# A change to a kernel

A Trainium2 kernel in raw Bass. Each change is traced through the code before it is run; then its result is given, and at the end why.

## The inputs

From the reference program:

~~~python
D_MODEL = 1024
BATCH = 1
SEQ = 512
DEPTH = 1
DEC_BATCH = 8
DEC_SEQ = 4
PAST_LEN = 1024
PAGE_SIZE = 128
HEAD_DIM = 64
N_Q_HEADS = 8
N_KV_HEADS = 2
Q_PER_KV = N_Q_HEADS // N_KV_HEADS
WINDOW = 128
ATTN_BLOCK = 128
ATTN_WIDTH = N_Q_HEADS * HEAD_DIM
KV_WIDTH = N_KV_HEADS * HEAD_DIM
CONV_WIDTH = D_MODEL // 4
CONV_K = 3
N_MEM = 256
N_MEM_HEADS = 4
MEM_WIDTH = N_MEM_HEADS * HEAD_DIM
MIX_WIDTH = ATTN_WIDTH + CONV_WIDTH + MEM_WIDTH
IN_WIDTH = ATTN_WIDTH + 2 * KV_WIDTH + 3 * CONV_WIDTH + MEM_WIDTH
N_EXPERTS = 32
TOP_K = 4
D_FF = D_MODEL
SWIGLU_LIMIT = 7.0
SWIGLU_ALPHA = 1.702
MOE_BLOCK = 128
EPS = 1e-5
ATTN_SCALE = HEAD_DIM ** -0.5
kernel_name = "hybrid_swa_shortconv_memxattn_moe_step"
_drawn_inputs = setup_inputs
def setup_inputs(seed: int = 0) -> dict:
    key = jax.random.key(seed)
    ks = jax.random.split(key, 24)
    f32 = jnp.float32
    win_len = min(WINDOW, PAST_LEN)
    def nrm(k, shape, scale):
        return jax.random.normal(k, shape, f32) * scale
    return {
        'x_prompt': nrm(ks[0], (BATCH, SEQ, D_MODEL), 1.0),
        'x_sample': nrm(ks[1], (DEC_BATCH, DEC_SEQ, D_MODEL), 1.0),
        'mem_prompt': nrm(ks[2], (BATCH, N_MEM, D_MODEL), 1.0),
        'cache_win_k': nrm(ks[3], (DEPTH, DEC_BATCH, win_len, N_KV_HEADS, HEAD_DIM), 1.0),
        'cache_win_v': nrm(ks[4], (DEPTH, DEC_BATCH, win_len, N_KV_HEADS, HEAD_DIM), 1.0),
        'state_conv': nrm(ks[5], (DEPTH, DEC_BATCH, CONV_K - 1, CONV_WIDTH), 1.0),
        'cache_mem_k': nrm(ks[6], (DEPTH, DEC_BATCH, N_MEM, N_MEM_HEADS, HEAD_DIM), 1.0),
        'cache_mem_v': nrm(ks[7], (DEPTH, DEC_BATCH, N_MEM, N_MEM_HEADS, HEAD_DIM), 1.0),
        'g_attn_norm': 1.0 + nrm(ks[8], (DEPTH, D_MODEL), 0.01),
        'w_in': nrm(ks[9], (DEPTH, D_MODEL, IN_WIDTH), D_MODEL ** -0.5),
        'conv_w': nrm(ks[10], (DEPTH, CONV_K, CONV_WIDTH), CONV_K ** -0.5),
        'attn_sinks': nrm(ks[11], (DEPTH, N_Q_HEADS), 0.5),
        'g_mem_norm': 1.0 + nrm(ks[12], (DEPTH, D_MODEL), 0.01),
        'w_mem_kv': nrm(ks[13], (DEPTH, D_MODEL, 2 * MEM_WIDTH), D_MODEL ** -0.5),
        'g_mix_out': 1.0 + nrm(ks[14], (DEPTH, MIX_WIDTH), 0.01),
        'w_out': nrm(ks[15], (DEPTH, MIX_WIDTH, D_MODEL), MIX_WIDTH ** -0.5),
        'g_ffn_norm': 1.0 + nrm(ks[16], (DEPTH, D_MODEL), 0.01),
        'w_router': nrm(ks[17], (DEPTH, D_MODEL, N_EXPERTS), D_MODEL ** -0.5),
        'b_router': nrm(ks[18], (DEPTH, N_EXPERTS), 0.01),
        'w_gate_up': nrm(ks[19], (DEPTH, N_EXPERTS, D_MODEL, 2 * D_FF), D_MODEL ** -0.5),
        'b_gate_up': nrm(ks[20], (DEPTH, N_EXPERTS, 2 * D_FF), 0.01),
        'w_down': nrm(ks[21], (DEPTH, N_EXPERTS, D_FF, D_MODEL), D_FF ** -0.5),
        'b_down': nrm(ks[22], (DEPTH, N_EXPERTS, D_MODEL), 0.01),
        'g_final': 1.0 + nrm(ks[23], (D_MODEL,), 0.01),
    }
def setup_inputs(seed=0):
    import zlib
    import numpy as np
    out = dict(_drawn_inputs(seed))
    spreads = {}
    factors = {'g_mem_norm': 2.885, 'b_gate_up': 8.0, 'b_down': 8.0, 'g_final': 5.795}
    for name, (base, spread) in spreads.items():
        noise = np.random.default_rng([zlib.crc32(name.encode()), seed]).standard_normal(out[name].shape)
        drawn = base * np.exp(spread * noise) if base else spread * noise
        out[name] = __import__('jax').numpy.asarray(drawn.astype(out[name].dtype))
    for name, factor in factors.items():
        out[name] = (out[name] * factor).astype(out[name].dtype)
    return out
~~~

## The kernel

This version passes the check below. Parts that the changes do not touch are left out, as marked.

~~~python
from contextlib import ExitStack
import numpy as np
import concourse.bass as bass
from concourse import mybir
F32 = mybir.dt.float32
F32R = mybir.dt.float32r
I32 = mybir.dt.int32
U32 = mybir.dt.uint32
ALU = mybir.AluOpType
ACT = mybir.ActivationFunctionType
AX = mybir.AxisListType
P = 128
D = 1024
KD = D // P
NPR, NB, TS = 512, 8, 4
NSM = NB * TS
NT = NPR + NSM
NTT = 5
# ... lines 19 to 21 left out
NE, TOPK = 32, 4
LIMIT, ALPHA = 7.0, 1.702
# ... lines 24 to 26 left out
HALF = NT // 2
BIG = -1e30
CAP = 104
EXTRA = 20
UB = 4
NCH = 6
CHW = 4096
HALVES = 2 * NCH
# ... lines 35 to 41 stand in the diff
assert EXTRA >= (NT * TOPK) // CAP
# ... lines 43 to 50 stand in the diff
def constants():
    c = np.zeros((P, NCONST), np.float32)
    p = np.arange(P)
    def put(name, v):
        c[:, slice(*_C[name])] = v
    put("ident", np.eye(P))
    put("tri", p[:, None] < p[None, :])
    put("ones", 1.0)
    dist = (P + p)[:, None] - np.arange(256)[None, :]
    put("dist", np.where((dist >= 0) & (dist < WIN), -dist, BIG))
    sb = np.zeros((P, 2, 160), np.float32)
    for r in range(2):
        for row in range(P):
            b, head, t = 4 * r + row // 32, (row // 4) % 8, row % 4
            slope = 2.0 ** -(head + 1)
            dc = WIN + t - np.arange(WIN)
            sb[row, r, :WIN] = np.where(dc < WIN, -slope * dc / SCALE, BIG)
            for j in range(NSM):
                ok = j // TS == b and j % TS <= t
# ... lines 70 to 83 stand in the diff
          g_final,
          y_prompt, y_sample, o_wkp, o_wvp, o_convp, o_mkp, o_mvp, o_wks, o_wvs, o_convs):
    ctx = ExitStack()
    with ctx:
# ... lines 88 to 94 stand in the diff
        def sem(name):
            if name not in sems:
                sems[name] = ctx.enter_context(nc.semaphore(name))
            return sems[name]
        with nc.sbuf_tensor("ring", [P, NBUF * CHW], F32) as ring:
# ... lines 100 to 104 left out
        with nc.sbuf_tensor("area", [P, 8192 + 13 * NT], F32) as area:
            pass
        area_r = sb("area_r", 8192 + 13 * NT, F32R)
        cst = sb("cst", _C["sbias"][0])
        vecs = sb("vecs", 62)
        bias_r = sb("bias_r", 3 * D, F32R)
        pick_r = sb("pick_r", 2 * CAP, F32R)
# ... lines 112 to 117 left out
        eid_i = sb("eid_i", EXTRA + 1, I32)
        idx_i = sb("idx_i", UB, I32)
        def c_(name, rows=P):
# ... lines 121 to 126 stand in the diff
            ap = t[:, off:off + n]
            if len(shape) == 1:
                return ap
            return ap.rearrange(f"p ({names}) -> p {names}", **{f"d{i}": s for i, s in enumerate(shape)})
        xrow = view(area, 0, [NTT, D])
        memrow = view(area, NTT * D, [2, D])
        junk = view(area, 7 * D, [D])
        wo = view(area, 0, [KD, D])
        zT = view(area, 8192, [13, NT])
# ... lines 136 to 139 left out
        xT0 = view(ring, wi_off - KD * NT, [KD, NT])
        wm = view(ring, wi_off - KD * NT - KD * 512, [KD, 512])
        S_OFF = wi_off - KD * NT - 6144
# ... lines 143 to 155 left out
        sq = view(ring, END - 8 * NT, [8, NT])
        h_off = END - 8 * NT - 8192
        xr = view(ring, h_off, [2, D])
        hrow = view(ring, h_off + 2048, [2, D])
        hnr = view(ring, h_off + 4096, [2, D])
        hnT = view(ring, h_off + 6144, [2, KD, P])
        junk_h = view(ring, 4 * CHW, [D])
        gffn = view(ring, 4 * CHW + D, [D])
        assert h_off >= 4 * CHW + 2 * D
        a = [0]
        def moe_buf(shape):
            v = view(area, a[0], shape)
            a[0] += int(np.prod(shape))
            return v
        xg = moe_buf([2, D])
        xH, xL, aH, aL = (view(area_r, a[0] + i * KD * CAP, [KD, CAP]) for i in range(4))
        a[0] += 4 * KD * CAP
        gt = moe_buf([2, 512])
# ... lines 174 to 189 stand in the diff
        R_OFF = NCH * CHW + (HBUF - 1) * HW
        hot4 = view(ring, R_OFF, [NTT, TOPK, NE])
        chosen = view(ring, R_OFF + 640, [NTT + 1, NE])
# ... lines 193 to 196 left out
        assert a[0] <= 8192 + 13 * NT, a[0]
        assert 2 * D + 3 * nbig + 12 * NTT * NE <= 8448
        yf = view(ring, 2 * CHW, [NTT, D])
        jf = view(ring, 2 * CHW + NTT * D, [D])
        gfin = view(ring, 2 * CHW + (NTT + 1) * D, [D])
# ... lines 202 to 204 left out
        sbias = view(ring, CHW + 2816, [2, 160])
        assert CHW + 2816 + 320 <= S_OFF
        bias_raw = view(ring, 0, [3 * D])
# ... lines 208 to 221 left out
        banks = [psum[:, i * 512:(i + 1) * 512] for i in range(8)]
        def wait(eng, name, value):
            if not isinstance(value, int) or value > 0:
                eng.wait_ge(sem(name), value)
# ... lines 226 to 234 left out
        UNITS = [("swa", n, 8, 256 if n else P) for n in range(4)] + \
# ... lines 236 to 241 left out
        def s_view(i):
            kind, n, nh, w = UNITS[i]
            return Sb[:, i % 2, 0:nh * w].rearrange("p (h k) -> p h k", h=nh)
        def s_psum(i):
            kind, n, nh, w = UNITS[i]
# ... lines 247 to 254 left out
        def raw_w(t, part=0, parts=1):
            n = HW // parts
            return view(raw_b[t // 2], (t % 2) * HW + part * n, [n])
        def low_w(t, part=0, parts=1):
            n = HW // parts
            return view(low_b[t // 2], (t % 2) * HW + part * n, [n])
        def high_w(t, part=0, parts=1):
            n = HW // parts
            return view(high_b[t % HBUF], part * n, [n])
        @block.sync
        def _(sp):
# ... lines 266 to 307 left out
            sp.dma_start(gffn, g_ffn.broadcast_to([P, D])).then_inc(sem("ld_gffn"), 16)
            for q in range(4):
                load_chunk(0, q)
            for j in range(NTT):
# ... lines 312 to 314 left out
                sp.dma_start(y_tbl[j * P:j * P + ROWS[j], :], hrow[0:ROWS[j], j % 2, :]).then_inc(sem(f"st_h{j % 2}"), 16)
# ... lines 316 to 326 left out
            def refill(n, q, expert):
                sp.wait_ge(sem("w_used"), n * HALVES + (2 * q + 2 - HALVES))
# ... lines 329 to 337 left out
            assert 2 * AHEAD > LEAD
# ... lines 339 to 341 left out
            with sp.If(flag > 0):
                with sp.Fori(0, EXTRA // UB) as it:
                    for u in range(UB):
                        e = sp.value_load(eid_i[0:1, bass.ds(it * UB + u, 1)], min_val=0, max_val=NE - 1)
                        for q in range(AHEAD, NCH):
                            refill(it * UB + (NE + u), q, e)
                        e = sp.value_load(eid_i[0:1, bass.ds(it * UB + (u + 1), 1)], min_val=0, max_val=NE - 1)
                        for q in range(AHEAD):
                            refill(it * UB + (NE + u + 1), q, e)
            last = flag * EXTRA + NE
            sp.wait_ge(sem("scattered"), last * 16)
            for j in range(NTT):
                sp.dma_start(yf[0:ROWS[j], j, :], y_tbl[j * P:j * P + ROWS[j], :]).then_inc(sem(f"ld_y{j}"), 16)
# ... lines 355 to 358 left out
            sp.wait_ge(sem("st_y"), 16 * NTT)
        @block.gpsimd
# ... lines 361 to 369 stand in the diff
                nc.gpsimd.tensor_tensor(rs7[0:n, r:r + 1], ms7[0:n, r:r + 1], mh[0:n, 0:1], ALU.pow).then_inc(sem("rs_ready"), 1)
            for i, (kind, n, nh, w) in enumerate(UNITS):
                s = s_view(i)
                pool.wait_ge(sem("rinv_ready"), i + 1)
                ri = rinv[:, 8 * (i % 2):8 * (i % 2) + nh].rearrange("p (h o) -> p h o", o=1).broadcast_to([P, nh, w])
                nc.gpsimd.tensor_tensor(s, s, ri, ALU.mult).then_inc(sem("p_ready"), 1)
            pool.wait_ge(sem("ss3_ready"), 1)
            nc.gpsimd.tensor_tensor(rs3, ss3, mh[:, 0:15], ALU.pow).then_inc(sem("rs3_ready"), 1)
            for j in range(NTT):
                pool.wait_ge(sem("ssh_ready"), j + 1)
                nc.gpsimd.tensor_tensor(rsh[0:ROWS[j], j:j + 1], ssh[0:ROWS[j], j:j + 1], mh[0:ROWS[j], 0:1],
# ... lines 381 to 389 stand in the diff
            bound = pool.alloc_register("bound")
            none = pool.value_load(eid_i[0:1, EXTRA:EXTRA + 1], min_val=0, max_val=0)
            def gather(n, k):
                pool.wait_ge(sem("idx_ready"), n + 1)
                pool.reg_add(bound, none, NT - 1)
                nc.gpsimd.indirect_dma_start(
                    xg[0:CAP, k % 2, :], None, hn_tbl[:, :],
                    bass.IndirectOffsetOnAxis(ap=idx_i[0:CAP, k % UB:k % UB + 1].bitcast(U32), axis=0),
                    bounds_check=bound, oob_is_err=False).then_inc(sem("gathered"), 16)
# ... lines 399 to 421 stand in the diff
                expert(u, u)
            with pool.Fori(1, NE // UB) as it:
                for u in range(UB):
                    expert(it * UB + u, u)
            with pool.If(flag > 0):
                with pool.Fori(0, EXTRA // UB) as it:
                    for u in range(UB):
                        expert(it * UB + (NE + u), u)
            last = flag * EXTRA + NE
# ... lines 431 to 436 left out
        def _(ac):
            ac.dma_start(cst[:, :], const_dram[:, 0:_C["sbias"][0]]).then_inc(sem("ld_cst"), 16)
            ac.dma_start(vecs[:, :], vectors).then_inc(sem("ld_vec"), 16)
            for r in range(7):
# ... lines 441 to 445 left out
                wait(ac, "ss_ready", r)
                nc.scalar.activation(junk[0:n], ap, ACT.Square, accum_out=ss7[0:n, r:r + 1]).then_inc(sem("ss_ready"), 1)
            ac.dma_start(sink[:, 0:8], attn_sinks[0:1, :].broadcast_to([P, 8])).then_inc(sem("ld_sm"), 16)
            ac.dma_start(brt[:, :], b_router[0:1, :].broadcast_to([P, NE])).then_inc(sem("ld_sm"), 16)
# ... lines 450 to 452 left out
            ac.dma_start(sbias, const_dram[:, _C["sbias"][0]:NCONST].rearrange("p (r k) -> p r k", r=2)).then_inc(sem("ld_sb"), 16)
# ... lines 454 to 461 left out
            def z_odd(i):
                ac.wait_ge(sem("z_pe"), 2 * i + 2)
                bank = (2 * i + 1) % 8 if 2 * i < NZ1 else 7
                nc.scalar.copy(zT[:, Z_ORDER[i], HALF:NT], banks[bank][:, 0:HALF]).then_inc(sem("z_act"), 1)
# ... lines 466 to 471 left out
            def softmax_exp(i):
                kind, n, nh, w = UNITS[i]
# ... lines 474 to 484 left out
            def move_out(i):
                kind, n, nh, w = UNITS[i]
# ... lines 487 to 524 left out
            for i in range(NU):
# ... lines 526 to 530 left out
                if i == 4:
                    ac.wait_ge(sem("ld_b"), 32)
                    nc.scalar.copy(bias_r[0:2 * NE, :], bias_raw[0:2 * NE]).then_inc(sem("bias_high"), 1)
# ... lines 534 to 544 left out
            for j in range(NTT):
# ... lines 546 to 549 left out
                wait(ac, "ssh_raw", j)
# ... lines 551 to 556 left out
            def high_part(n, t):
                ac.wait_ge(sem(f"chunk{t // 2}"), n * 16 + 16)
                wait(ac, "w_used", n * HALVES + (t - HBUF + 1))
                nc.scalar.copy(high_w(t), raw_w(t)).then_inc(sem("w_high"), 1)
            def y_rows(n, k):
                ac.wait_ge(sem("w_used"), n * HALVES)
                wait(ac, "scattered", n * 16 - 32)
                for half in range(2):
# ... lines 565 to 573 stand in the diff
            def x_high(n):
                for half in range(2):
                    ac.wait_ge(sem("xg_pe"), n * 2 + (half + 1))
                    nc.scalar.copy(xH[:, 4 * half:4 * half + 4, :], split(banks[half][:, 0:4 * CAP], 4)).then_inc(sem("x_high"), 1)
            def expert(n, k):
                for t in range(HALVES):
# ... lines 580 to 587 left out
                    high_part(n + (t + LEAD) // HALVES, (t + LEAD) % HALVES)
# ... lines 589 to 593 left out
            for t in range(LEAD):
# ... lines 595 to 606 left out
            ac.dma_start(gfin, g_final.rearrange("(a n) -> a n", a=1).broadcast_to([P, D])).then_inc(sem("ld_gf"), 16)
            for j in range(NTT):
                n = ROWS[j]
                ac.wait_ge(sem(f"ld_y{j}"), 16)
                wait(ac, "ssf_raw", j)
# ... lines 612 to 615 left out
        def _(dv):
            chain = [0]
            def link(ins):
                chain[0] += 1
                ins.then_inc(sem("dve_chain"), 1)
                dv.wait_ge(sem("dve_chain"), chain[0])
# ... lines 622 to 626 left out
            def ms(r):
                n = row_tile(r)[1]
                dv.wait_ge(sem("ss_ready"), r + 1)
                v.tensor_scalar(ms7[0:n, r:r + 1], ss7[0:n, r:r + 1], 1.0 / D, EPS, ALU.mult, ALU.add).then_inc(sem("ms_ready"), 1)
            def norm(r):
                ap, n = row_tile(r)
                dv.wait_ge(sem("rs_ready"), r + 1)
                v.tensor_scalar(ap, ap, rs7[0:n, r:r + 1], None, ALU.mult).then_inc(sem("xn_ready"), 1)
            def rows_T(r):
                n = row_tile(r)[1]
                for half in range(2):
# ... lines 638 to 642 left out
                    v.tensor_tensor(dst, src, g, ALU.mult).then_inc(sem("xT_ready"), 1)
# ... lines 644 to 651 left out
            link(v.tensor_tensor(selt, sink[:, 0:8], c_("sel"), ALU.mult))
# ... lines 653 to 668 left out
            def scores(i):
                kind, n, nh, w = UNITS[i]
# ... lines 671 to 684 left out
                if kind in ("swa", "sswa"):
# ... lines 686 to 688 left out
                    v.tensor_tensor(sarg[:, par:par + nh], negm[:, par:par + nh], sink[:, sk], ALU.add).then_inc(sem("negm_ready"), 1)
                else:
                    v.tensor_scalar(negm[:, par:par + nh], mx[:, 0:nh], -SCALE, None, ALU.mult).then_inc(sem("negm_ready"), 1)
            def denominators(i):
                kind, n, nh, w = UNITS[i]
# ... lines 694 to 714 left out
            def conv_gate(c):
                v.tensor_tensor(zT[:, 4 + c, :], zT[:, 4 + c, :], zT[:, 11 + c, :], ALU.mult).then_inc(sem("conv_done"), 1)
# ... lines 717 to 729 left out
            for i in range(NU):
# ... lines 731 to 749 left out
                if i == 7:
                    dv.wait_ge(sem("bias_high"), 1)
                    v.tensor_tensor(bias_r[NE:2 * NE, :], bias_raw[NE:2 * NE], bias_r[NE:2 * NE, :], ALU.subtract).then_inc(sem("bias_low"), 1)
# ... lines 753 to 760 left out
            for t in range(8):
                dv.wait_ge(sem("sq_ready"), t + 1)
                v.tensor_scalar(zT[:, t, :], zT[:, t, :], vecs[:, G_MIX + t:G_MIX + t + 1], None, ALU.mult).then_inc(sem("mix_ready"), 1)
# ... lines 764 to 780 left out
            def h_rows(j):
# ... lines 782 to 785 left out
                for half in range(2):
                    cols = slice(half * 512, (half + 1) * 512)
                    for part in range(3):
                        dv.wait_ge(sem("h_pe"), j * 6 + half * 3 + part + 1)
# ... lines 790 to 796 left out
            def h_norm(j):
# ... lines 798 to 801 left out
                v.tensor_scalar(ssh[0:n, j:j + 1], ssh[0:n, j:j + 1], 1.0 / D, EPS, ALU.mult, ALU.add).then_inc(sem("ssh_ready"), 1)
# ... lines 803 to 805 left out
                v.scalar_tensor_tensor(out=hnr[0:n, par, :], in0=hrow[0:n, par, :], scalar=rsh[0:n, j:j + 1], in1=gffn[0:n],
                                       op0=ALU.mult, op1=ALU.mult).then_inc(sem("hn_ready"), 1)
            def logits(j):
                n, par = ROWS[j], j % 2
                dv.wait_ge(sem("lg_pe"), j + 1)
                v.tensor_tensor(lg[0:n, j, :], banks[6][0:n, 0:NE], brt[0:n, :], ALU.add).then_inc(sem("lg_ready"), 1)
            m_ = chosen[:, 0:NTT, :]
            def choose(j):
                link(v.max(top[:, j, :], lg[:, j, :]))
                link(v.max_index(tid[:, j, :], top[:, j, :], lg[:, j, :]))
                v.tensor_tensor(lm[:, j, :], lg[:, j, :], top[:, j, 0:1].broadcast_to([P, NE]), ALU.subtract).then_inc(sem("lgm_ready"), 1)
                link(v.tensor_copy(tidf[:, j, :], tid[:, j, 0:TOPK]))
                for k in range(TOPK):
                    last = v.tensor_scalar(hot4[:, j, k, :], c_("iota"), tidf[:, j, k:k + 1], c_("valid")[:, j:j + 1],
                                           ALU.is_equal, ALU.mult)
                link(last)
                v.tensor_reduce(m_[:, j, :], hot4[:, j].rearrange("p k e -> p e k"), AX.X, ALU.add).then_inc(sem("m_ready"), 1)
# ... lines 823 to 831 left out
                    choose(j - 1)
            logits(NTT - 1)
# ... lines 834 to 843 stand in the diff
            link(v.tensor_tensor(gx, gx, m_, ALU.mult))
            gs = wk[:, 6, 0:NTT].rearrange("p (j o) -> p j o", o=1)
            link(v.tensor_reduce(gs, gx, AX.X, ALU.add))
            link(v.tensor_tensor(gs, gs, c_("valid").rearrange("p (j o) -> p j o", o=1), ALU.mult))
            inv = wk[:, 7, 0:NTT].rearrange("p (j o) -> p j o", o=1)
            link(v.tensor_scalar(inv, c_("valid").rearrange("p (j o) -> p j o", o=1), -1.0, 1.0, ALU.mult, ALU.add))
            link(v.tensor_tensor(gs, gs, inv, ALU.add))
            link(v.reciprocal(inv, gs))
            link(v.memset(gate, 0.0))
            link(v.memset(posm, -1.0))
# ... lines 854 to 859 stand in the diff
            link(v.scalar_tensor_tensor(out=pt, in0=pos, scalar=1.0, in1=m_, op0=ALU.add, op1=ALU.mult))
# ... lines 861 to 869 stand in the diff
            link(v.tensor_copy(cnt, banks[0][:, 160:192]))
            link(v.tensor_reduce(wk[:, 9, 0:1], cnt, AX.X, ALU.max))
# ... lines 872 to 874 left out
            with dv.If(flag > 0):
# ... lines 876 to 878 left out
                for b in range(2, BLOCKS):
                    link(v.scalar_tensor_tensor(out=nb, in0=cnt, scalar=b * CAP + 0.5, in1=nb, op0=ALU.is_gt, op1=ALU.add))
                src, dst = ci, t0
                link(v.tensor_copy(ci, nb))
                for s in (1, 2, 4, 8, 16):
                    link(v.tensor_copy(dst[:, 0:s], src[:, 0:s]))
                    link(v.tensor_tensor(dst[:, s:NE], src[:, s:NE], src[:, 0:NE - s], ALU.add))
                    src, dst = dst, src
                inc = src
                link(v.tensor_tensor(cx, inc, nb, ALU.subtract))
                sel, tmp, shf = (b[:, 0:EXTRA * NE].rearrange("p (i e) -> p i e", e=NE) for b in (big1, big2, big3))
                for i in range(EXTRA):
                    bi = c_("blk")[:, i:i + 1]
                    link(v.tensor_scalar(tmp[:, i, :], inc, bi, None, ALU.is_gt))
                    link(v.tensor_scalar(sel[:, i, :], cx, bi, None, ALU.is_le))
                    link(v.tensor_scalar(shf[:, i, :], cx, bi, float(-CAP), ALU.subtract, ALU.mult))
                link(v.tensor_tensor(sel, sel, tmp, ALU.mult))
                link(v.tensor_scalar(shf, shf, float(CAP), None, ALU.add))
                one = wk[:, 7, 0:EXTRA]
                link(v.tensor_reduce(one, sel, AX.X, ALU.add))
                link(v.tensor_scalar(one, one, -1.0, None, ALU.add))
                for j in range(NTT):
                    pj, gj = posm[:, j, NE:NE + EXTRA], gate[:, j, NE:NE + EXTRA]
                    pe_ = posm[:, j:j + 1, 0:NE].broadcast_to([P, EXTRA, NE])
                    link(v.tensor_tensor(tmp, pe_, shf, ALU.subtract))
                    link(v.tensor_tensor(tmp, tmp, sel, ALU.mult))
                    link(v.tensor_reduce(pj, tmp, AX.X, ALU.add))
                    link(v.tensor_tensor(pj, pj, one, ALU.add))
                    link(v.tensor_tensor(tmp, gate[:, j:j + 1, 0:NE].broadcast_to([P, EXTRA, NE]), sel, ALU.mult))
                    link(v.tensor_reduce(gj, tmp, AX.X, ALU.add))
                for i in range(EXTRA):
                    link(v.tensor_tensor(tmp[:, i, :], sel[:, i, :], c_("iota"), ALU.mult))
                link(v.tensor_reduce(one, tmp, AX.X, ALU.add))
# ... lines 912 to 917 stand in the diff
            dv.wait_ge(sem("dve_chain"), chain[0])
            v.memset(mx, 0.0).then_inc(sem("route_ready"), 1)
# ... lines 920 to 933 stand in the diff
                    dv.wait_ge(sem("x_high"), n * 2 + (half + 1))
                    v.tensor_tensor(xL[:, hs, :], split(banks[half][:, 0:4 * CAP], 4), xH[:, hs, :], ALU.subtract).then_inc(sem("x_low"), 1)
            def act_low(n, fh):
                hs = slice(fh * 4, fh * 4 + 4)
# ... lines 938 to 976 stand in the diff
                low_part(0, t)
            x_low(0)
# ... lines 979 to 983 left out
            with dv.If(flag > 0):
                with dv.Fori(0, EXTRA // UB) as it:
# ... lines 986 to 988 left out
            for j in range(NTT):
                n = ROWS[j]
                dv.wait_ge(sem("ssf_raw"), j + 1)
                v.tensor_scalar(ssf[0:n, j:j + 1], ssf[0:n, j:j + 1], 1.0 / D, EPS, ALU.mult, ALU.add).then_inc(sem("ssf_ready"), 1)
                dv.wait_ge(sem("rsf_ready"), j + 1)
                v.scalar_tensor_tensor(out=yf[0:n, j, :], in0=yf[0:n, j, :], scalar=rsf[0:n, j:j + 1], in1=gfin[0:n],
                                       op0=ALU.mult, op1=ALU.mult).then_inc(sem("yf_ready"), 1)
        @block.tensor
        def _(pe):
            mm, tr = nc.tensor.matmul, nc.tensor.transpose
# ... lines 999 to 1052 left out
            def scores(i):
                kind, n, nh, w = UNITS[i]
# ... lines 1055 to 1087 left out
            def outputs(i):
                kind, n, nh, w = UNITS[i]
# ... lines 1090 to 1215 left out
            for j in range(NTT):
                n = ROWS[j]
                for half in range(2):
# ... lines 1219 to 1223 left out
                    for part, tiles in enumerate(PARTS):
                        if j >= 1:
                            pe.wait_ge(sem("h_ready"), 2 * j - 1 + half)
                        for t in tiles:
                            if j == 0 and half == 0:
                                pe.wait_ge(sem("mix_ready"), t + 1)
                            last = mm(banks[half * 3 + part][0:n, :], zT[:, t, j * P:j * P + n], wo[:, t, half * 512:(half + 1) * 512],
# ... lines 1231 to 1237 left out
            mm(split(banks[0][:, 0:(NTT + 1) * NE], NTT + 1), c_("tri"), chosen, start=True, stop=False, skip_group_check=True)
            for i in range(NTT):
                last = mm(split(banks[0][:, (i + 1) * NE:(NTT + 1) * NE], NTT - i), c_("ones"),
                          chosen[:, i:i + 1, :].broadcast_to([P, NTT - i, NE]), start=False, stop=(i == NTT - 1), skip_group_check=True)
# ... lines 1242 to 1285 stand in the diff
                        kk = (t % 2) * 4 + i
                        last = products(bank, xH[:, kk, :], xL[:, kk, :], wh[:, i, :], wl[:, i, :], kk == KD - 1)
                    last.then_inc(sem("w_used"), 1)
                    if t == 1:
                        info(n + 1, k + 1)
                    if t == 5:
# ... lines 1292 to 1298 stand in the diff
                        pe.wait_ge(sem("act_low"), n * 2 + (f0 // 4 + 1))
                    split_done(n, t)
                    wh, wl = split(high_w(t), 2), split(low_w(t), 2)
                    for i in range(2):
                        for dh in range(2):
                            cols = slice(dh * 512, (dh + 1) * 512)
                            last = products(banks[4 + dh][0:CAP, :], aH[:, f0 + i, :], aL[:, f0 + i, :], wh[:, i, cols], wl[:, i, cols],
                                            f0 + i == KD - 1)
                        if t == 9 and i == 0:
                            act_rows(n, 1)
# ... lines 1309 to 1314 stand in the diff
            x_rows(0, 0)
            for u in range(UB):
# ... lines 1317 to 1320 left out
            with pe.If(flag > 0):
                with pe.Fori(0, EXTRA // UB) as it:
                    for u in range(UB):
                        expert(it * UB + (NE + u), u)
def laid_out(x):
# ... lines 1326 to 1328 left out
    return {
# ... lines 1330 to 1334 left out
        "vectors": np.concatenate([cols(x["g_attn_norm"]), cols(x["g_mem_norm"]),
                                   cols(np.concatenate([heads(g_mix[:512, None])[:, 0], g_mix[512:]])),
                                   cols(x["conv_w"]), cols(x["state_conv"])], axis=1),
        "w_in": np.concatenate([heads(w_in.T[:512]).T, w_in[:, 512:]], axis=1),
# ... lines 1339 to 1363 left out
~~~

## The check

Each version is built for the chip and then run in the instruction-level simulator with its race detector on. The run must end, and the outputs must be finite and agree with the reference within bounds. A version can fail by a data race, a semaphore race, a deadlock, NaN or inf, wrong values, a read of memory that it has not written, or a refusal by the build. The simulator fills memory that was never written with NaN and refuses most reads of bytes that still belong to an earlier tile.

## Change 1, to the kernel above

~~~diff
--- before.py
+++ after.py
@@ -35,7 +35,6 @@
 HW = CHW // 2
 LEAD = 3
 HBUF = 4
-POOL_T = (2, 5, 8, 11)
 NBUF = NCH + HBUF // 2
 assert NE % UB == 0 and EXTRA % UB == 0 and HALVES % HBUF == 0
 BLOCKS = -(-NT // CAP)
@@ -43,8 +42,8 @@
 _C = {}
 _n = 0
 for _name, _w in (("ident", P), ("tri", P), ("ones", P), ("dist", 256), ("slot", CAP),
-                  ("tokid", NTT), ("pad", 1), ("sel", 8), ("valid", NTT), ("iota", NE), ("blk", EXTRA),
-                  ("mhalf", 16), ("eye2", NE), ("sbias", 320)):
+                  ("tokid", NTT), ("sel", 8), ("valid", NTT), ("iota", NE), ("blk", EXTRA),
+                  ("mhalf", 16), ("limit", 1), ("alimit", 1), ("eye2", NE), ("sbias", 320)):
     _C[_name] = (_n, _n + _w)
     _n += _w
 NCONST = _n
@@ -70,14 +69,15 @@
                 sb[row, r, WIN + j] = -slope * (t - j % TS) / SCALE if ok else BIG
     put("sbias", sb.reshape(P, 320))
     put("slot", np.arange(CAP)[None, :])
-    put("tokid", P * np.arange(NTT)[None, :] + p[:, None])
-    put("pad", (NT + p)[:, None])
+    put("tokid", P * np.arange(NTT)[None, :] + p[:, None] - NT)
     put("sel", (p[:, None] // 4) % 8 == np.arange(8)[None, :])
     put("valid", np.arange(NTT)[None, :] * P + p[:, None] < NT)
     put("iota", np.arange(NE)[None, :])
     put("eye2", p[:, None] % NE == np.arange(NE)[None, :])
     put("blk", np.arange(EXTRA)[None, :])
     put("mhalf", -0.5)
+    put("limit", LIMIT)
+    put("alimit", LIMIT * ALPHA)
     return c
 def build(nc, x_prompt, x_sample, mem_prompt, cache_win_k, cache_win_v, win_kT, mem_kT, cache_mem_v,
           vectors, w_in, attn_sinks, w_mem_kv, w_out, g_ffn, w_router, b_router, w_gate_up, w_down, biases,
@@ -88,7 +88,7 @@
         const_dram = nc.inline_tensor(constants(), name="shape_constants")
         const_dram = const_dram.ap() if hasattr(const_dram, "ap") else const_dram
         hn_tbl = nc.dram_tensor("hn_tbl", (NT, D), F32, kind="Internal").ap()
-        y_tbl = nc.dram_tensor("y_tbl", (NT + CAP, D), F32, kind="Internal").ap()
+        y_tbl = nc.dram_tensor("y_tbl", (NT, D), F32, kind="Internal").ap()
         def sb(name, w, dt=F32):
             return ctx.enter_context(nc.sbuf_tensor(name, [P, w], dt))
         sems = {}
@@ -121,6 +121,7 @@
             a, b = _C[name]
             return cst[0:rows, a:b]
         ident = c_("ident")
+        limit, alimit = c_("limit"), c_("alimit")
         def view(t, off, shape):
             n = int(np.prod(shape))
             names = " ".join(f"d{i}" for i in range(len(shape)))
@@ -174,16 +175,18 @@
         sg = moe_buf([2, 512])
         up = moe_buf([2, 512])
         yrow = moe_buf([2, D])
-        hot = moe_buf([2, NTT, CAP])
+        hot = view(area_r, a[0], [2, NTT, CAP])
+        a[0] += 2 * NTT * CAP
         NVC = NE + EXTRA + 1
         a_route = a[0]
         posm = moe_buf([NTT, NVC])
         gate = moe_buf([NTT, NVC])
-        rv = moe_buf([2, NTT, 3])
+        rv = view(area_r, a[0], [2, NTT, 4])
+        rv_all = view(area_r, a[0] + 2 * NTT * 4, [NVC, NTT, 4])
+        a[0] += (2 + NVC) * NTT * 4
         gcol = moe_buf([UB])
         cnt = moe_buf([NE])
         ptab = moe_buf([NVC])
-        wk2 = moe_buf([2])
         nbig = max(NTT * TOPK, EXTRA) * NE
         big1, big2, big3 = (view(area, 2 * D + i * nbig, [nbig]) for i in range(3))
         wk = view(area, 2 * D + 3 * nbig, [12, NTT * NE])
@@ -361,9 +364,8 @@
         def _(pool):
             pool.wait_ge(sem("ld_cst"), 16)
             mh = c_("mhalf")
-            def low_part(n, t):
-                pool.wait_ge(sem("w_high"), n * HALVES + (t + 1))
-                nc.gpsimd.tensor_tensor(low_w(t, 1, 2), raw_w(t, 1, 2), high_w(t, 1, 2), ALU.subtract).then_inc(sem("w_low_pool"), 1)
+            nc.gpsimd.memset(bias_r[2 * NE:P, :], 0.0).then_inc(sem("pad_rows"), 1)
+            nc.gpsimd.memset(pick_r[2 * NE:P, :], 0.0).then_inc(sem("pad_rows"), 1)
             for r in range(7):
                 n = row_tile(r)[1]
                 pool.wait_ge(sem("ms_ready"), r + 1)
@@ -381,9 +383,15 @@
                                         ALU.pow).then_inc(sem("rsh_ready"), 1)
             pool.wait_ge(sem("lg_pe"), NTT)
             nc.gpsimd.memset(xg, 0.0).then_inc(sem("zeroed"), 1)
-            nc.gpsimd.memset(yrow[:, 1, :], 0.0).then_inc(sem("zeroed"), 1)
-            pool.wait_ge(sem("zeroed"), 2)
-            pool.dma_start(y_tbl[NT:NT + CAP, :], yrow[0:CAP, 1, :]).then_inc(sem("pad_rows"), 16)
+            pool.wait_ge(sem("zeroed"), 1)
+            def prepare(n, k):
+                wait(pool, "info_pe", n - 1)
+                nc.gpsimd.tensor_copy(rv[:, k % 2], rv_all[:, bass.ds(n, 1)].rearrange("p o j c -> p (o j) c")).then_inc(sem("rv_ready"), 1)
+                wait(pool, "w_used", (n - 2) * HALVES + 9)
+                nc.gpsimd.tensor_copy(pick_r[0:2 * NE, (k % 2) * CAP:(k % 2 + 1) * CAP],
+                                      ptab[0:2 * NE, bass.ds(n, 1)].broadcast_to([2 * NE, CAP])).then_inc(sem("pick_ready"), 1)
+            pool.wait_ge(sem("gates_ready"), 1)
+            prepare(0, 0)
             pool.wait_ge(sem("route_ready"), 1)
             for par, n in ((0, 3), (1, 2)):
                 pool.wait_ge(sem(f"st_hn{par}"), 16 * n)
@@ -399,23 +407,18 @@
             def scatter(n, k):
                 pool.wait_ge(sem("yrow_ready"), n * 2)
                 wait(pool, "scattered", n * 16 - 16)
-                pool.reg_add(bound, none, NT + CAP - 1)
+                pool.reg_add(bound, none, NT - 1)
                 nc.gpsimd.indirect_dma_start(
                     y_tbl[:, :], bass.IndirectOffsetOnAxis(ap=idx_i[0:CAP, (k - 1) % UB:(k - 1) % UB + 1].bitcast(U32), axis=0),
                     yrow[0:CAP, (k - 1) % 2, :], None,
-                    bounds_check=bound, oob_is_err=True, compute_op=ALU.add).then_inc(sem("scattered"), 16)
+                    bounds_check=bound, oob_is_err=False, compute_op=ALU.add).then_inc(sem("scattered"), 16)
             flag = pool.value_load(flag_i[0:1, 0:1], min_val=0, max_val=1)
             def expert(n, k):
+                prepare(n + 1, k + 1)
                 if not isinstance(n, int) or n > 0:
                     scatter(n, k)
-                low_part(n, 5)
                 gather(n + 1, k + 1)
-                low_part(n, 8)
-                low_part(n, 11)
-                low_part(n + 1, 2)
             gather(0, 0)
-            low_part(0, 2)
-            pool.wait_ge(sem("pad_rows"), 16)
             for par, n in ((0, 3), (1, 2)):
                 pool.wait_ge(sem(f"st_h{par}"), 16 * n)
             for u in range(UB):
@@ -565,9 +568,11 @@
                     nc.scalar.activation(yrow[0:CAP, (k - 1) % 2, half * 512:(half + 1) * 512], banks[4 + half][0:CAP, :],
                                          ACT.Copy, scale=gcol[0:CAP, (k - 1) % UB:(k - 1) % UB + 1]).then_inc(sem("yrow_ready"), 1)
             def gate_sigmoid(n, fh):
-                ac.wait_ge(sem("gate_ready"), n * 2 + (fh + 1))
-                wait(ac, "act_ready", n * 2 + (fh - 1))
-                nc.scalar.activation(sg[0:CAP, fh, :], gt[0:CAP, fh, :], ACT.Sigmoid, scale=ALPHA).then_inc(sem("sig_ready"), 1)
+                ac.wait_ge(sem("w_used"), n * HALVES + 4 * fh + 4)
+                nc.scalar.activation(gt[0:CAP, fh, :], banks[2 * fh][0:CAP, :], ACT.Relu, bias=limit[0:CAP], scale=-1.0).then_inc(sem("over_ready"), 1)
+                wait(ac, "glu_ready", n * 2 + (fh - 1))
+                ac.wait_ge(sem("over_ready"), n * 2 + (fh + 1))
+                nc.scalar.activation(sg[0:CAP, fh, :], gt[0:CAP, fh, :], ACT.Sigmoid, bias=alimit[0:CAP], scale=-ALPHA).then_inc(sem("sig_ready"), 1)
             def act_high(n, fh):
                 ac.wait_ge(sem("act_pe"), n * 2 + (fh + 1))
                 nc.scalar.copy(aH[:, 4 * fh:4 * fh + 4, :], split(banks[6 + fh][:, 0:4 * CAP], 4)).then_inc(sem("act_high"), 1)
@@ -834,10 +839,9 @@
             dv.wait_ge(sem("lg_ready"), NTT)
             choose(NTT - 1)
             v.memset(eid_i[:, EXTRA:EXTRA + 1], 0)
-            v.tensor_copy(rv[:, 0, :, 0:1], c_("tokid").rearrange("p (j o) -> p j o", o=1))
-            v.tensor_copy(rv[:, 1, :, 0:1], c_("tokid").rearrange("p (j o) -> p j o", o=1))
-            v.memset(rv[:, :, :, 2:3], 1.0)
-            v.memset(wk2, 0.0)
+            v.memset(rv_all, 0.0).then_inc(sem("rv_clear"), 1)
+            dv.wait_ge(sem("rv_clear"), 1)
+            v.tensor_copy(rv_all[:, :, :, 0], c_("tokid").rearrange("p (o j) -> p o j", o=1).broadcast_to([P, NVC, NTT]))
             dv.wait_ge(sem("m_ready"), NTT)
             dv.wait_ge(sem("gexp_ready"), 1)
             gx = wk[:, 1, :].rearrange("p (j e) -> p j e", j=NTT)
@@ -854,6 +858,11 @@
             link(v.memset(ptab, 0.0))
             link(v.tensor_copy(ptab[:, 0:NE], c_("eye2")))
             link(v.tensor_tensor(gate[:, :, 0:NE], gx, inv.broadcast_to([P, NTT, NE]), ALU.mult))
+            def gate_parts(e0, e1):
+                g = gate[:, :, e0:e1].rearrange("p j e -> p e j")
+                link(v.tensor_copy(rv_all[:, e0:e1, :, 1], g))
+                return v.tensor_tensor(rv_all[:, e0:e1, :, 2], g, rv_all[:, e0:e1, :, 1], ALU.subtract)
+            gate_parts(0, NE).then_inc(sem("gates_ready"), 1)
             dv.wait_ge(sem("pos_pe"), 1)
             pos = banks[0][:, 0:160].rearrange("p (j e) -> p j e", j=NTT)
             pt = wk[:, 8, :].rearrange("p (j e) -> p j e", j=NTT)
@@ -861,9 +870,6 @@
             link(v.tensor_scalar(posm[:, :, 0:NE], pt, -1.0, None, ALU.add))
             def hot_slots(n, k):
                 wait(dv, "info_pe", n - 1)
-                wait(dv, "w_used", (n - 2) * HALVES + 9)
-                v.tensor_copy(rv[:, k % 2, :, 1:2], gate[:, :, bass.ds(n, 1)])
-                v.tensor_copy(pick_r[0:2 * NE, (k % 2) * CAP:(k % 2 + 1) * CAP], ptab[0:2 * NE, bass.ds(n, 1)].broadcast_to([2 * NE, CAP]))
                 v.tensor_tensor(hot[:, k % 2], c_("slot").rearrange("p (o s) -> p o s", o=1).broadcast_to([P, NTT, CAP]),
                                 posm[:, :, bass.ds(n, 1)].broadcast_to([P, NTT, CAP]), ALU.is_equal).then_inc(sem("hot_ready"), 1)
             hot_slots(0, 0)
@@ -912,6 +918,7 @@
                 link(v.tensor_copy(eid_i[:, 0:EXTRA], one))
                 link(v.tensor_tensor(tmp, sel, c_("eye2").rearrange("p (o e) -> p o e", o=1).broadcast_to([P, EXTRA, NE]), ALU.mult))
                 link(v.tensor_reduce(ptab[:, NE:NE + EXTRA], tmp, AX.X, ALU.add))
+                link(gate_parts(NE, NE + EXTRA))
                 skipped = chain[0] - c0
             with dv.Else():
                 v.memset(eid_i[:, 0:EXTRA], 0).then_inc(sem("dve_chain"), skipped)
@@ -920,14 +927,9 @@
             def slot_info(n, k):
                 dv.wait_ge(sem("info_pe"), n + 1)
                 wait(dv, "scattered", n * 16 - 48)
-                info = banks[6][0:CAP, 416:419]
-                free, t = wk2[0:CAP, 0:1], wk2[0:CAP, 1:2]
-                v.tensor_scalar(free, info[:, 2:3], -1.0, 1.0, ALU.mult, ALU.add).then_inc(sem("in_a"), 1)
-                v.tensor_copy(gcol[0:CAP, k % UB:k % UB + 1], info[:, 1:2])
-                dv.wait_ge(sem("in_a"), n + 1)
-                v.scalar_tensor_tensor(out=t, in0=free, scalar=c_("pad")[0:CAP], in1=info[:, 0:1], op0=ALU.mult, op1=ALU.add).then_inc(sem("in_b"), 1)
-                dv.wait_ge(sem("in_b"), n + 1)
-                v.tensor_copy(idx_i[0:CAP, k % UB:k % UB + 1], t).then_inc(sem("idx_ready"), 1)
+                info = banks[6][0:CAP, 416:420]
+                v.tensor_scalar(idx_i[0:CAP, k % UB:k % UB + 1], info[:, 0:1], float(NT), None, ALU.add).then_inc(sem("idx_ready"), 1)
+                v.tensor_reduce(gcol[0:CAP, k % UB:k % UB + 1], info[:, 1:3], AX.X, ALU.add).then_inc(sem("gcol_ready"), 1)
             def x_low(n):
                 for half in range(2):
                     hs = slice(half * 4, half * 4 + 4)
@@ -938,39 +940,40 @@
                 dv.wait_ge(sem("act_high"), n * 2 + (fh + 1))
                 v.tensor_tensor(aL[:, hs, :], split(banks[6 + fh][:, 0:4 * CAP], 4), aH[:, hs, :], ALU.subtract).then_inc(sem("act_low"), 1)
             def low_part(n, t):
-                parts = 1 if t in POOL_T else 2
                 dv.wait_ge(sem("w_high"), n * HALVES + (t + 1))
-                for part in range(parts):
-                    last = v.tensor_tensor(low_w(t, part, 2), raw_w(t, part, 2), high_w(t, part, 2), ALU.subtract)
-                last.then_inc(sem("w_low"), 1)
+                v.tensor_tensor(low_w(t), raw_w(t), high_w(t), ALU.subtract).then_inc(sem("w_low"), 1)
+            def clip_up(n, fh):
+                dv.wait_ge(sem("w_used"), n * HALVES + 4 * fh + 4)
+                wait(dv, "act_pe", n * 2 + (fh - 1))
+                v.tensor_scalar(up[0:CAP, fh, :], banks[2 * fh + 1][0:CAP, :], LIMIT, -LIMIT, ALU.min, ALU.max).then_inc(sem("up_ready"), 1)
             def swiglu(n, fh):
                 m = n * 2 + fh
-                g, u = gt[0:CAP, fh, :], up[0:CAP, fh, :]
-                dv.wait_ge(sem("w_used"), n * HALVES + 4 * fh + 4)
-                v.tensor_scalar(g, banks[2 * fh][0:CAP, :], LIMIT, None, ALU.min).then_inc(sem("gate_ready"), 1)
-                wait(dv, "act_pe", m - 1)
-                v.tensor_scalar(u, banks[2 * fh + 1][0:CAP, :], LIMIT, -LIMIT, ALU.min, ALU.max).then_inc(sem("up_ready"), 1)
-                dv.wait_ge(sem("gate_ready"), m + 1)
+                u, g = up[0:CAP, fh, :], sg[0:CAP, fh, :]
+                dv.wait_ge(sem("sig_ready"), m + 1)
+                v.scalar_tensor_tensor(out=g, in0=banks[2 * fh][0:CAP, :], scalar=LIMIT, in1=g, op0=ALU.min, op1=ALU.mult).then_inc(sem("glu_made"), 1)
+                dv.wait_ge(sem("glu_made"), m + 1)
                 dv.wait_ge(sem("up_ready"), m + 1)
-                v.scalar_tensor_tensor(out=u, in0=u, scalar=1.0, in1=g, op0=ALU.add, op1=ALU.mult).then_inc(sem("prod_ready"), 1)
-                dv.wait_ge(sem("prod_ready"), m + 1)
-                dv.wait_ge(sem("sig_ready"), m + 1)
-                v.tensor_tensor(u, u, sg[0:CAP, fh, :], ALU.mult).then_inc(sem("act_ready"), 1)
-            def ahead(t):
-                return {7: (), 8: (10, 11), 9: (), 10: (12, 13)}.get(t, (t + LEAD,))
+                v.scalar_tensor_tensor(out=u, in0=u, scalar=1.0, in1=g, op0=ALU.add, op1=ALU.mult).then_inc(sem("glu_ready"), 1)
+            AHEAD_T = {0: (3,), 1: (4,), 2: (5,), 3: (6,), 5: (8,), 6: (9,), 7: (10,), 8: (11,), 11: (13, 14)}
             def expert(n, k):
                 for t in range(HALVES):
                     if t == 0:
                         hot_slots(n + 1, k + 1)
                     if t == 2:
                         slot_info(n + 1, k + 1)
-                    if t in (4, 8):
-                        swiglu(n, (t - 4) // 4)
+                    if t == 4:
+                        clip_up(n, 0)
+                        low_part(n, 7)
+                        swiglu(n, 0)
+                    if t == 8:
+                        clip_up(n, 1)
+                        swiglu(n, 1)
                     if t in (6, 10):
                         act_low(n, (t - 6) // 4)
                     if t == 10:
+                        low_part(n + 1, 0)
                         x_low(n + 1)
-                    for lead in ahead(t):
+                    for lead in AHEAD_T.get(t, ()):
                         low_part(n + lead // HALVES, lead % HALVES)
             slot_info(0, 0)
             for t in range(LEAD):
@@ -1242,44 +1245,44 @@
             last.then_inc(sem("pos_pe"), 1)
             def info(n, k):
                 pe.wait_ge(sem("hot_ready"), n + 1)
+                pe.wait_ge(sem("rv_ready"), n + 1)
                 wait(pe, "act_low", n * 2 - 3)
                 for j in range(NTT):
-                    last = mm(banks[6][0:CAP, 416:419], hot[:, k % 2, j, :], rv[:, k % 2, j, :], start=(j == 0), stop=(j == NTT - 1))
+                    last = mm(banks[6][0:CAP, 416:420], hot[:, k % 2, j, :], rv[:, k % 2, j, :], start=(j == 0), stop=(j == NTT - 1))
                 last.then_inc(sem("info_pe"), 1)
             def x_rows(n, k):
                 pe.wait_ge(sem("gathered"), n * 16 + 16)
-                wait(pe, "up_ready", n * 2 - 1)
+                wait(pe, "glu_made", n * 2 - 1)
                 for half in range(2):
                     for q in range(4):
                         kk = half * 4 + q
                         last = tr(banks[half][:, q * CAP:(q + 1) * CAP], xg[0:CAP, k % 2, kk * P:(kk + 1) * P], ident[0:CAP, 0:CAP])
                     last.then_inc(sem("xg_pe"), 1)
             def act_rows(n, fh):
-                pe.wait_ge(sem("act_ready"), n * 2 + (fh + 1))
+                pe.wait_ge(sem("glu_ready"), n * 2 + (fh + 1))
                 if fh == 0:
-                    pe.wait_ge(sem("idx_ready"), n + 2)
+                    pe.wait_ge(sem("gcol_ready"), n + 2)
                 for q in range(4):
                     last = tr(banks[6 + fh][:, q * CAP:(q + 1) * CAP], up[0:CAP, fh, q * P:(q + 1) * P], ident[0:CAP, 0:CAP])
                 last.then_inc(sem("act_pe"), 1)
             def split_done(n, t):
                 pe.wait_ge(sem("w_low"), n * HALVES + (t + 1))
-                if t in POOL_T:
-                    pe.wait_ge(sem("w_low_pool"), n * len(POOL_T) + (POOL_T.index(t) + 1))
             def products(bank, high, low, wh, wl, stop):
                 mm(bank, high, wh, start=False, stop=False)
                 mm(bank, low, wh, start=False, stop=False)
                 return mm(bank, high, wl, start=False, stop=stop)
             def expert(n, k):
-                pick = pick_r[0:2 * NE, (k % 2) * CAP:(k % 2 + 1) * CAP]
+                pick = pick_r[:, (k % 2) * CAP:(k % 2 + 1) * CAP]
                 for t in range(8):
                     q = t // 2
                     bank = banks[q][0:CAP, :]
                     if t == 0:
                         pe.wait_ge(sem("x_low"), n * 2 + 2)
+                        pe.wait_ge(sem("pick_ready"), n + 1)
                     if t == 4:
-                        wait(pe, "up_ready", n * 2)
+                        wait(pe, "glu_made", n * 2)
                     if t % 2 == 0:
-                        mm(bank, pick, bias_r[0:2 * NE, q * 512:(q + 1) * 512], start=True, stop=False)
+                        mm(bank, pick, bias_r[:, q * 512:(q + 1) * 512], start=True, stop=False)
                     split_done(n, t)
                     wh, wl = split(high_w(t), 4), split(low_w(t), 4)
                     for i in range(4):
@@ -1292,7 +1295,7 @@
                         act_rows(n, 0)
                 wait(pe, "yrow_ready", n * 2)
                 for dh in range(2):
-                    mm(banks[4 + dh][0:CAP, :], pick, bias_r[0:2 * NE, 2048 + dh * 512:2048 + (dh + 1) * 512], start=True, stop=False)
+                    mm(banks[4 + dh][0:CAP, :], pick, bias_r[:, 2048 + dh * 512:2048 + (dh + 1) * 512], start=True, stop=False)
                 for t in range(8, HALVES):
                     f0 = (t - 8) * 2
                     if f0 % 4 == 0:
@@ -1309,6 +1312,7 @@
                     last.then_inc(sem("w_used"), 1)
                     if t == 9:
                         x_rows(n + 1, k + 1)
+            pe.wait_ge(sem("pad_rows"), 2)
             info(0, 0)
             pe.wait_ge(sem("route_ready"), 1)
             flag = pe.value_load(flag_i[0:1, 0:1], min_val=0, max_val=1)
~~~

### Trace

1. Hunks in order.
- Constants: `POOL_T` and `pad` go; `limit` and `alimit` come, before `eye2` and `sbias`; `tokid` is shifted by -NT.
- `y_tbl` shrinks to NT rows.
- `hot`, `rv` and the new `rv_all` are F32R views of `area_r`; `wk2` goes.
- Pool: `low_part` goes; memsets of rows 64..127 of `bias_r` and `pick_r` (`pad_rows`); `prepare` fills `rv` and `pick_r` (`rv_ready`, `pick_ready`); the scatter is bounded by NT-1 and skips.
- ACT: Relu from bank 2*fh into `gt` (`over_ready`), then Sigmoid into `sg`.
- DVE: `rv_all` fill, `gate_parts`, shorter `slot_info`, `clip_up`, new `swiglu`, `AHEAD_T`.
- PE: four-column `info`, new waits, 128-row bias products.

2. Space. The cursor runs: xg 2048, x/a splits 5376, gt/sg/up 8448, yrow 10496, hot 11536, posm and gate 12066, rv plus rv_all 1100 giving 13166, gcol 13170, cnt 13202, ptab 13255. The limit is 8192 + 13*544 = 15264 floats, a margin of over 7 KiB before any unseen buffer. `wk` ends at 2048 + 1920 + 1920 = 5888, inside its assertion.

3. `rv_all` occupies 12106..13166, which is zT tiles 7 to 9. Is anyone still reading zT? `memset(rv_all)` follows `lg_ready` at NTT and all `h_rows`, which waited `h_pe`; the projection on tiles 0..7 has finished by then. Whether a store DMA or another reader of tiles 8 and 9 stands in the omitted lines cannot be seen. The printed readers, such as `conv_gate`, all precede the projection.

4. Constants. `cst` spans up to `_C["sbias"][0]`, so the `limit` and `alimit` columns are loaded with it. ACT reads them only after `w_used`, which descends from PE transposes using `ident` of the same load.

5. Index values. A token gives tokid - NT, between -544 and -1 for valid rows; 0/1 times an integer below 1024 loses nothing even in a reduced format. `slot_info` adds 544. An empty slot sums to 0, becoming 544, beyond NT-1; gather and scatter both have `oob_is_err=False`, so they skip it. Invalid rows have m_=0, posm=-1, and match no slot. Duplicate 544s never write, so the repeated-destination hazard does not arise. Skipped gather rows hold zeros (`memset(xg, 0.0)`) or older finite rows.

6. Gates. `gate_parts` copies g into column 1 in F32R, links, then writes g minus that into column 2; the reduce over `info[:,1:3]` restores g. Column 3 is zero from the memset, which `rv_clear` orders before the tokid copy. All columns of 0..52 are therefore written. Both `info` operands are F32R and written through F32R views. Columns 416:420 lie in bank 6 past the 416 that `act_rows` uses.

7. Is `rv_all` for extra blocks ready when Pool copies it? `link(gate_parts(NE, NE+EXTRA))` comes before `skipped = chain[0] - c0`, so the Else increments the same count, two links included. `prepare(0,0)` needs only column 0, signalled by `gates_ready`, with `ptab` linked earlier; `prepare(1)` and later come after `route_ready`. At n+1=32 with flag 0, the zeros and tokid are read. The largest index, 52, is below NVC=53.

8. `prepare` slots. For n=2 it waits info_pe 1: info(0) has read rv slot 0. The pick wait is (2-2)*12+9 = 9: expert 0 has issued and finished t=8, and its last pick reads came before that. For n=20 the values are 19 and 225, likewise. PE waits `rv_ready` n+1 and `pick_ready` n+1. UB is even, so k%2 matches n%2.

9. Can Pool's order lock? Pool does prepare(n+1), scatter(n), gather(n+1). info(n+1), at PE t=1 of expert n, needs prepare(n+1), which needs info_pe n and w_used 12(n-1)+9, both earlier. scatter(n) needs yrow of expert n-1; gather(n+1) needs idx_ready n+2 from that info. PE needs gather only at t=9. No cycle.

10. DVE schedule. Lows go 0,1,2 up front, then 3,4,5,6 at t=0..3, 7 inside t=4, 8,9,10,11 at t=5..8, 12 at t=10, 13 and 14 at t=11: each once, ascending, so `w_low` counts match `split_done`. At t=4, clip_up waits w_used 12n+4, which needs lows up to 3, present. Low 7 waits high 7, whose write needs w_used 12n+4. At t=8, clip_up needs w_used 12n+8, with low 7 done and glu_ready already produced for `act_rows(n,0)`. PE t=9 needs low 9, done at t=6; its `act_rows(n,1)` needs swiglu of t=8. At t=11, low 14 needs high 14 and so w_used 12n+11, and PE t=10 needs low 10. It closes, subject to the omitted ACT loop order.

11. SwiGLU. Relu(7-g) then sigmoid(7a - a*relu) equals sigmoid(a*min(g,7)). DVE then forms min(g,7)*sig and (up+1) times it, as required. `sg` is overwritten by Sigmoid only after glu_ready 2n+fh-1, the previous use of that half: for n=1, fh=0 that is 1. `gt` is reread after over_ready.

12. Bank conflicts. ACT reads bank 2*fh while DVE reads 2*fh+1; DVE touches bank 2*fh only after `sig_ready`, itself after Relu. PE refilling banks 0 and 1 in x_rows(n+1) waits glu_made 2n+1. Does that cover clip_up on bank 1? `glu_made` is issued before the up_ready wait, but after clip_up(n,0) on DVE's strict FIFO, so it does; and PE passed `act_rows(n,0)` at t=5, which waits glu_ready 2n+1, issued after up_ready. Bank 3 likewise through `act_rows(n-1,1)` at t=9. In bank 6, act_rows waits gcol_ready n+2, the later of two reads on DVE's strict FIFO (the Trainium skill's TensorE page), and info(n+1) waits act_low 2n-1.

13. y_rows has no visible wait on gcol. w_used 12n includes act_rows(n-1,0), which waited gcol_ready n+1, covering slot_info(n-1). The idx and gcol rewrite waits `scattered`: for slot_info(n+1) that is 16n-32, n-2 scatters, covering expert n-3 of the same slot.

14. Added rows: PE waits pad_rows 2, both memsets by Pool; no DMA now raises that name. Rows 64..127 of both operands are zero, so products add zero; ACT and DVE write only rows 0..63. GpSimd touches only SBUF in `prepare` and the memsets, as the skill's GPSIMD page demands. Removing the yrow memset leaves y_rows to write rows 0:CAP before each scatter.

15. Weighing. Nothing printed fails. The riskiest new access is PE refilling bank 1 after the wait changed from up_ready to glu_made; `pe.wait_ge(sem("glu_ready"), n * 2 + (fh + 1))` closes it. The residual doubt is unseen readers of zT tiles 8 and 9 under `rv_all`. The forecast is a pass.

Verdict before the run: it passes the check (chance of passing: 77 in 100).

### Result

The version was refused by the build.

~~~text
AssertionError: memset: ap has dtype dt.float32r, which MEMSET cannot write (the compiler back end fails NEFF generation with NCC_IXCG864, an ISA check); memset a float32 bitcast of the access pattern instead, ap.bitcast(dt.float32), which fills it with the constant's float32 bits (a float32r matmul truncates the low 12 mantissa bits of whatever the tile holds)
  line 1365, in kernel: build(nc, *args)
  line 363, in build: @block.gpsimd
  line 367, in _: nc.gpsimd.memset(bias_r[2 * NE:P, :], 0.0).then_inc(sem("pad_rows"), 1)
~~~

## Trying a fix

The build stops at `nc.gpsimd.memset(bias_r[2 * NE:P, :], 0.0)`, line 367 of the message: MEMSET cannot write an access pattern of dtype float32r, and `bias_r` is allocated with `F32R`. The change added this memset so that rows 64..127 are zero in the 128-row bias product. Its next line does the same to `pick_r`, also `F32R`. The change also made the new `rv_all` a view of `area_r`, which is `F32R`, and DVE clears it with `v.memset(rv_all, 0.0)`; the build, halted in the Pool block, reported neither. A repair can write the same zero bytes through a float32 pattern. The bitcast that the message names does so at each memset, and leaves the tiles float32r for the copies and the matmuls.

~~~diff
--- before.py
+++ after.py
@@ -365,6 +365,6 @@
             pool.wait_ge(sem("ld_cst"), 16)
             mh = c_("mhalf")
-            nc.gpsimd.memset(bias_r[2 * NE:P, :], 0.0).then_inc(sem("pad_rows"), 1)
-            nc.gpsimd.memset(pick_r[2 * NE:P, :], 0.0).then_inc(sem("pad_rows"), 1)
+            nc.gpsimd.memset(bias_r[2 * NE:P, :].bitcast(F32), 0.0).then_inc(sem("pad_rows"), 1)
+            nc.gpsimd.memset(pick_r[2 * NE:P, :].bitcast(F32), 0.0).then_inc(sem("pad_rows"), 1)
             for r in range(7):
                 n = row_tile(r)[1]
@@ -840,5 +840,5 @@
             choose(NTT - 1)
             v.memset(eid_i[:, EXTRA:EXTRA + 1], 0)
-            v.memset(rv_all, 0.0).then_inc(sem("rv_clear"), 1)
+            v.memset(rv_all.bitcast(F32), 0.0).then_inc(sem("rv_clear"), 1)
             dv.wait_ge(sem("rv_clear"), 1)
             v.tensor_copy(rv_all[:, :, :, 0], c_("tokid").rearrange("p (o j) -> p o j", o=1).broadcast_to([P, NVC, NTT]))
~~~

All three printed memsets on float32r tiles now go through float32 patterns of the same width, so addresses, shapes and semaphore counts stay as they were, and zero has the same bits in both types. No space is added. The remaining risk is a second fault that the build error hid: the first run never reached the simulator, and the order of the left-out ACT loop and the early readers of the area under `rv_all` are unseen. A pass is more likely than not. Chance of passing: 77 in 100.

The patched version failed with a data race.

~~~text
RaceCondition: Serialization hazard (Pool instruction with Q7 core 0 writing SBUF partitions 64-79 then Pool instruction with Q7 core 4 writing SBUF partitions 64-79): the earlier instruction is Pool instruction #6 and engine Pool is only synchronized with Pool instructions through #4 when the current instruction issues; two Q7 cores both reading, or both writing, the same 16 SBUF partitions at the same time can corrupt data and hang the Pool engine (seen on trn2 hardware). Make the Pool engine wait for the earlier instruction's completion before it issues the current one.
Earlier instruction:
I-874 :  PL Memset out=[dt.float32@pick_r_set+13312:[[208, 64], [1, 208]]] mode=Const constant=0  update:S[pad_rows]++1
Current instruction:
[cut]
~~~

### A second try, on top of the first

The first cause was right: the build accepts the bitcast memsets, and a fault that the refusal hid now shows. The earlier instruction, Pool #6, is the memset of `pick_r` rows 64..127. A Pool instruction counts its Q7 cores from its start partition, so core 0 writes partitions 64-79. The current instruction is cut; by the code it is likely the first `ALU.pow` on `rs7[0:n, r:r + 1]`, which starts at partition 0, so that its core 4 writes partitions 64-79. `ms_ready` orders Pool after DVE, not after #6; the message gives synchronization only through #4. The change's memsets set this off, `bias_r` included. Pool needs a wait for both or an explicit drain before anything that starts at partition 0 and writes any of partitions 64-127, so one wait for `pad_rows` 2 goes directly after them. The other printed Pool compute instructions start at partition 0.

~~~diff
--- before.py
+++ after.py
@@ -367,4 +367,5 @@
             nc.gpsimd.memset(bias_r[2 * NE:P, :].bitcast(F32), 0.0).then_inc(sem("pad_rows"), 1)
             nc.gpsimd.memset(pick_r[2 * NE:P, :].bitcast(F32), 0.0).then_inc(sem("pad_rows"), 1)
+            pool.wait_ge(sem("pad_rows"), 2)
             for r in range(7):
                 n = row_tile(r)[1]
~~~

The two memsets share one core mapping and raise `pad_rows` to 2, so the wait is met without any other engine and cannot lock. It orders Pool after both before the powers and before `prepare`. PE's own wait for 2 keeps its count. What remains is a later fault that this early race hid, in the new schedule or in left-out lines; trace steps 8 to 12 found none, so a pass is likelier than not. Chance of passing: 76 in 100.

The patched version passed the check.

The run confirms both repairs together, though not on a chip: the float32 bitcasts let the build through, and the `pad_rows` wait removes the Pool hazard. No run tested the bitcast on `rv_all` alone. The two patches together cure both faults. The message cuts off the current instruction; that it is the first power is inferred from the printed code. The added wait gives up only the chance for Pool cores to go on while others finish the memsets. A wait placed just before that power, after `ms_ready`, would order it equally.

## Why change 1 failed

For the first fault, the dtype rule comes from the message. In the printed lines before the change, every memset went to a tile not declared F32R.

The second fault rests on another rule. The Trainium skill's GPSIMD page says that program order does not hold the eight Q7 cores together: a core starts its share of the next Pool instruction while others may still be busy. The cores are counted from the operand's start partition, so an operand that starts at partition 64 gives a block of 16 partitions to another core than an operand that starts at 0.

Before the change every printed Pool compute operand started at partition 0, so each core kept to its own partitions and no such wait was needed. The two memsets are the first to start elsewhere. They agree with each other, so one wait for both is enough.

On a chip. The build refuses this version, so no program exists and nothing reaches a chip.

The trace in hindsight. Step 14 left two gaps. Its "GpSimd touches only SBUF in `prepare` and the memsets" checks the memory, and asks neither the dtype of the output nor its start partition. Step 6 took "Column 3 is zero from the memset" as given, although step 1 had recorded that the new `rv_all` is an F32R view.

Step 14 also counted both memsets only as something PE waits for. No step asked what orders them before Pool's own next instruction, although `2 * NE` is 64 and the powers that follow start at partition 0. Step 15's "Nothing printed fails" therefore missed both faults.

The float32r memsets stood out against the old code, whose printed fills of `bias_r` and `pick_r` were copies and a subtraction. The patched version passed, with the schedule of steps 8 to 12 unchanged.

To carry over. When a change adds a memset, or moves a tile that is memset into a float32r buffer, check the dtype of its access pattern: MEMSET is refused on float32r, and a float32 bitcast of the pattern passes.
